# A change to a kernel

A Trainium2 kernel in Tile. Each change is traced through the code before it is run; then its result is given, and at the end why.

## The inputs

From the reference program:

~~~python
D_MODEL = 1024
BATCH = 1
SEQ = 2048
DEPTH = 2
CTX_LEN = 256
GRID_W = 64
HG_HEADS = 4
HG_DK = 64
HG_DV = 64
HG_W = HG_HEADS * HG_DV
MLA_HEADS = 4
MLA_NOPE = 128
MLA_ROPE = 64
MLA_DV = 128
MLA_Q_RANK = 256
MLA_KV_RANK = 128
MLA_QK = MLA_NOPE + MLA_ROPE
MLA_W = MLA_HEADS * MLA_DV
MLA_SCALE = MLA_QK ** -0.5
GLA_HEADS = 4
GLA_DK = 32
GLA_DV = 64
GLA_GATE_RANK = 16
GLA_TAU = 16.0
GLA_W = GLA_HEADS * GLA_DV
MIX_W = HG_W + MLA_W + GLA_W
CHUNK = 64
Q_BLOCK = 128
ROPE_BASE = 10000.0
ROPE_FREQS = MLA_ROPE // 4
NORM_EPS = 1e-6
FORGET_MIN = 1e-6
DEEPNORM_ALPHA = (2 * DEPTH) ** 0.25
DEEPNORM_BETA = (8 * DEPTH) ** -0.25
IN_SPLITS = (HG_HEADS * HG_DK, HG_HEADS * HG_DK, HG_HEADS * HG_DK, HG_W, HG_W,
             MLA_Q_RANK, MLA_KV_RANK, MLA_ROPE, MLA_W,
             GLA_HEADS * GLA_DK, GLA_HEADS * GLA_DK, GLA_W, GLA_GATE_RANK, GLA_GATE_RANK, GLA_W)
IN_W = sum(IN_SPLITS)
kernel_name = "hymba_hgrn2_mla_gla_prefix_trunk"
F32 = jnp.float32
def setup_inputs(seed: int = 0) -> dict:
    key = jax.random.key(seed)
    ks = jax.random.split(key, 19)
    def nrm(k, shape, s):
        return jax.random.normal(k, shape, F32) * s
    D = D_MODEL
    return {
        "x": nrm(ks[0], (BATCH, SEQ, D), 1.0),
        "c": nrm(ks[1], (BATCH, D), 1.0),
        "ctx": nrm(ks[2], (BATCH, CTX_LEN, D), 1.0),
        "c_ctx": nrm(ks[3], (D,), 1.0),
        "w_mod": nrm(ks[4], (DEPTH, D, 3 * D), 0.5 * D ** -0.5),
        "b_mod": nrm(ks[5], (DEPTH, 3 * D), 0.02),
        "w_in": nrm(ks[6], (DEPTH, D, IN_W), D ** -0.5),
        "w_out": nrm(ks[7], (DEPTH, MIX_W, D), DEEPNORM_BETA * MIX_W ** -0.5),
        "ln_g": 1.0 + nrm(ks[8], (DEPTH, D), 0.02),
        "ln_b": nrm(ks[9], (DEPTH, D), 0.02),
        "hg_lb_logits": nrm(ks[10], (DEPTH, 2, HG_HEADS * HG_DK), 0.5),
        "hg_norm_g": 1.0 + nrm(ks[11], (DEPTH, HG_DV), 0.02),
        "mla_q_norm_g": 1.0 + nrm(ks[12], (DEPTH, MLA_Q_RANK), 0.02),
        "mla_kv_norm_g": 1.0 + nrm(ks[13], (DEPTH, MLA_KV_RANK), 0.02),
        "mla_w_uq": nrm(ks[14], (DEPTH, MLA_Q_RANK, MLA_HEADS * MLA_QK), MLA_Q_RANK ** -0.5),
        "mla_w_ukv": nrm(ks[15], (DEPTH, MLA_KV_RANK, MLA_HEADS * (MLA_NOPE + MLA_DV)),
                          MLA_KV_RANK ** -0.5),
        "gla_w_a2": nrm(ks[16], (DEPTH, 2, GLA_GATE_RANK, GLA_HEADS * GLA_DK),
                         GLA_GATE_RANK ** -0.5),
        "gla_b_a": nrm(ks[17], (DEPTH, 2, GLA_HEADS * GLA_DK), 0.1),
        "gla_norm_g": 1.0 + nrm(ks[18], (DEPTH, GLA_DV), 0.02),
    }
def setup_inputs(seed=0):
    import zlib
    import numpy as np
    out = dict(_drawn_inputs(seed))
    spreads = {}
    factors = {'ctx': 8.0,
     'c_ctx': 8.0,
     'b_mod': 8.0,
     'hg_lb_logits': 8.0,
     'hg_norm_g': 8.0,
     'mla_q_norm_g': 8.0,
     'mla_kv_norm_g': 8.0,
     'mla_w_uq': 8.0,
     'mla_w_ukv': 3.131,
     'gla_w_a2': 6.224,
     'gla_b_a': 8.0,
     'gla_norm_g': 8.0}
    for name, (base, spread) in spreads.items():
        noise = np.random.default_rng([zlib.crc32(name.encode()), seed]).standard_normal(out[name].shape)
        drawn = base * np.exp(spread * noise) if base else spread * noise
        out[name] = __import__('jax').numpy.asarray(drawn.astype(out[name].dtype))
    for name, factor in factors.items():
        out[name] = (out[name] * factor).astype(out[name].dtype)
    return out
~~~

## The kernel

This version passes the check below. Parts that the changes do not touch are left out, as marked.

~~~python
from contextlib import ExitStack
import concourse.bass as bass
import concourse.tile as tile
from concourse import mybir
from concourse.masks import make_identity
F32 = mybir.dt.float32
F32R = mybir.dt.float32r
U8 = mybir.dt.uint8
AF = mybir.ActivationFunctionType
ALU = mybir.AluOpType
AX = mybir.AxisListType
PSUM = bass.MemoryType.PSUM
DRAM = bass.MemoryType.DRAM
P = 128
D = 1024
KD = D // P
CTX = 256
NCT = CTX // P
DEPTH = 2
TCOLS = 1024
NCOLS = 2016
ALPHA = float((2 * DEPTH) ** 0.25)
# ... lines 23 to 29 stand in the diff
        pd[1] = parts
    return bass.AP(ap.tensor, ap.offset + offset, [pd] + [list(d) for d in dims])
class Route:
    def __init__(self, make, *groups):
# ... lines 34 to 38 left out
    def tile(self, shape, dtype, tag=None, bufs=1, name=None):
        return self.pools[tag or name].tile(shape, dtype, tag=tag or name, bufs=bufs, name=name)
class Trunk:
    def __init__(self, ctx, tc, io, nlat):
        self.tc = tc
        self.nc = tc.nc
        self.io = io
# ... lines 46 to 51 stand in the diff
        self.constants()
    def pool(self, ctx, psum=False):
        self.npool += 1
        kw = dict(space=PSUM) if psum else {}
        return ctx.enter_context(self.tc.tile_pool(name=f"pool{self.npool}", bufs=1, reuse_waits="tile", **kw))
    def split(self, hi, lo, src, hi_eng="act", lo_eng="dve"):
        nc = self.nc
        if hi_eng == "act":
            nc.scalar.copy(hi, src)
        else:
            nc.vector.tensor_copy(hi, src)
        if lo_eng == "pool":
            nc.gpsimd.tensor_tensor(lo, src, hi, op=ALU.subtract)
        else:
            nc.vector.tensor_tensor(lo, src, hi, op=ALU.subtract)
    def rsqrt(self, pool, v, n, name):
        r = pool.tile([P, n], F32, tag=name, name=name)
        self.nc.gpsimd.tensor_tensor(r, v, self.mhalf[:, :n], op=ALU.pow)
        return r
    def constants(self):
# ... lines 72 to 83 stand in the diff
            nc.sync.dma_start(out=mf, in_=io["lmask"])
            nc.vector.tensor_copy(self.mask, mf)
    def scratch(self, l):
        d, c, nt = self.dpool, self.cpool, self.nt
        S = {}
# ... lines 89 to 102 stand in the diff
        nc, io, c = self.nc, self.io, self.cpool
        cs = c.tile([P, 2, KD], F32, name="cs")
        nc.sync.dma_start(out=cs[:, 0], in_=io["c"][0].rearrange("(k p) -> p k", p=P))
        nc.sync.dma_start(out=cs[:, 1], in_=io["c_ctx"].rearrange("(k p) -> p k", p=P))
        self.sc = c.tile([P, KD, 2], F32, name="sc")
        nc.scalar.activation(self.sc.rearrange("p k i -> p i k"), cs, AF.Sigmoid)
        nc.vector.tensor_mul(self.sc, self.sc, cs.rearrange("p i k -> p k i"))
    def mod_first(self, S, R, ps, first):
        nc, io = self.nc, self.io
        pm = [ps.tile([2, 512], F32, tag="pj", bufs=4, name="pm") for _ in range(4)]
# ... lines 113 to 121 left out
        row = R.tile([2, 2 * D], F32, tag="srow", name="mrow")
        pt = ps.tile([P, 2 * KD, 2], F32, tag="tz", name="pmt")
# ... lines 124 to 186 left out
        lb = c.tile([P, 4], F32, name="lb")
        nc.vector.tensor_tensor(lb, lg[:, 0], lg[:, 1], op=ALU.add)
        nc.vector.tensor_tensor(lb, lb, lg[:, 0], op=ALU.subtract)
        nc.vector.tensor_scalar(lb, lb, 0.0, 1.0, op0=ALU.max, op1=ALU.min)
        oml = c.tile([P, 4], F32, name="oml")
# ... lines 192 to 295 left out
    GROUPS = ([(TCOLS + 1536, 224), (TCOLS + 1760, 256)] + [(256 * g, 256) for g in range(4)]
              + [(TCOLS + 256 * g, 256) for g in range(6)])
    NGROUP = len(GROUPS)
    def group_weights(self, l, R, g, first=False):
        nc = self.nc
        c0, n = self.GROUPS[g]
# ... lines 302 to 310 left out
    def normed_pair(self, l, S, R, ps, pr, plain=False):
# ... lines 312 to 317 left out
            st = R.tile([P, 2, 6], F32, tag="st", bufs=2, name="st")
            for i in range(2):
                nc.vector.bn_stats(st[:, i, :], xt[:, i * 512:(i + 1) * 512])
            mv = R.tile([P, 2], F32, tag="mv", bufs=2, name="mv")
# ... lines 322 to 348 left out
    def split_pair(self, R, hf, hi_eng="dve"):
# ... lines 350 to 355 left out
    def group(self, l, S, R, ps, g, w, h, pairs):
        nc = self.nc
        c0, n = self.GROUPS[g]
        skip = l == DEPTH - 1 and (g in (1, 2) or g > 7)
        def natural(pr):
            pj = ps.tile([P, 2, 256], F32, tag="pj", bufs=4, name="pj")
            for j in range(2):
                tk = slice(j * P, (j + 1) * P)
                for k in range(KD):
                    for a, b in ((0, 0), (0, 1), (1, 0)):
                        nc.tensor.matmul(pj[:, j, :n], h[pr][a][:, k, tk], w[b][:, k, :n],
                                         start=(k == 0 and a + b == 0), stop=(k == KD - 1 and a == 1))
            return pj
        def transposed(pr):
            pj = ps.tile([P, 2, 256], F32, tag="pj", bufs=4, name="pj")
            for j in range(2):
                cs = slice(j * P, (j + 1) * P)
                for k in range(KD):
                    for a, b in ((0, 0), (1, 0), (0, 1)):
                        nc.tensor.matmul(pj[:, j, :], w[b][:, k, cs], h[pr][a][:, k, :],
                                         start=(k == 0 and a + b == 0), stop=(k == KD - 1 and b == 1))
# ... lines 377 to 391 stand in the diff
            elif g == 1:
# ... lines 393 to 425 stand in the diff
                    nc.vector.tensor_copy(o, pj)
                else:
                    nc.scalar.activation(o, pj, AF.Silu)
                    if g < 10:
                        gc = S["gcat"][:, (g - 8) * 256:(g - 7) * 256]
                        nc.vector.tensor_tensor(o, o, gc.unsqueeze(1).to_broadcast([P, 2, 256]), op=ALU.mult)
                dst = S["nat"][pr * 256:pr * 256 + 256, (g - 6) * 256:(g - 5) * 256]
                nc.sync.dma_start(out=dst.rearrange("(j p) n -> p j n", p=P), in_=o)
            yield
        if g == 0:
            self.gla_decay(S, R, xs, pairs)
    def rope(self, pool, out, src, t, per_tile):
# ... lines 438 to 446 left out
        ta = pool.tile([P, 4, 64], F32, tag="ropa", name="ropa")
        tb = pool.tile([P, 4, 64], F32, tag="ropb", name="ropb")
# ... lines 449 to 460 left out
        ss = pool.tile([P, 2], F32, tag="ss", bufs=2, name="ss")
# ... lines 462 to 465 left out
    def key_latents(self, S, pp, ps, pj, pr, xs):
# ... lines 467 to 485 left out
        pt = ps.tile([P, 4, P], F32, tag="tr", bufs=2, name="ptl")
# ... lines 487 to 491 left out
        tt = pp.tile([P, 4, P], F32, tag="ltt", bufs=2, name="ltt")
# ... lines 493 to 499 left out
        tk = slice(pr * 256, pr * 256 + 256)
        nc.sync.dma_start(out=S["kT"][:, :, tk], in_=tt.rearrange("p (c j) n -> p c (j n)", c=2))
        nc.sync.dma_start(out=S["kN"][:, t:t + 2, :], in_=cn)
    def query_latents(self, S, pp, ps, pj, pr):
# ... lines 504 to 509 left out
        pt = ps.tile([P, 2, 2, P], F32, tag="tr", bufs=2, name="ptl")
        for b in range(2):
            for j in range(2):
                nc.tensor.transpose(pt[:, b, j, :], cn[:, j, b * P:(b + 1) * P], self.ident)
        tt = pp.tile([P, 2, 256], F32, tag="ltt", bufs=2, name="ltt")
        nc.scalar.copy(tt, pt.rearrange("p b j n -> p b (j n)"))
        nc.sync.dma_start(out=S["cqT"][:, :, pr * 256:pr * 256 + 256], in_=tt)
    def gla_decay(self, S, pp, xs, pairs):
        nc = self.nc
        n = len(pairs)
        for d in range(2):
            x = xs[:, d, :n, :]
            a = pp.tile([P, 3, 256], F32, tag="gab", name="gab")[:, :n, :]
            nc.vector.scalar_tensor_tensor(out=a, in0=x, scalar=-1.0, in1=x, op0=ALU.mult, op1=ALU.max)
            nc.scalar.activation(a, a, AF.Exp, scale=-1.0)
# ... lines 525 to 734 stand in the diff
        cq = ap.tile([P, 2, 256], F32, tag="cq", bufs=2, name="cq")
        nc.sync.dma_start(out=cq, in_=S["cqT"][:, :, t * P:t * P + 256])
        ch = ap.tile([P, 2, 256], F32R, tag="cqh", name="cqh")
        cl = ap.tile([P, 2, 256], F32R, tag="cql", name="cql")
        self.split(ch, cl, cq)
        G["qh"], G["ql"] = [], []
        for hp in range(2):
            qh = ap.tile([P, 2, 256], F32R, tag="qh", bufs=4, name="qh")
            ql = ap.tile([P, 2, 256], F32R, tag="ql", bufs=4, name="ql")
            pq = aps.tile([P, 2, 256], F32, tag="mi", name="pq")
# ... lines 745 to 755 left out
        for j in range(2):
            pr = aps.tile([P, 256], F32, tag="mi", name="pr")
            tk = slice(j * P, (j + 1) * P)
# ... lines 759 to 764 left out
            src = pr.rearrange("p (h f) -> p h f", h=4)
# ... lines 766 to 770 left out
            pt = aps.tile([P, 4, P], F32, tag="mi", name="ptq")
            for h in range(4):
                nc.tensor.transpose(pt[:, h, :], qn[:, h].rearrange("p i f -> p (i f)"), self.ident)
            rh = ap.tile([P, 4, P], F32R, tag="rh", bufs=3, name="rh")
            rl = ap.tile([P, 4, P], F32R, tag="rl", bufs=3, name="rl")
            self.split(rh, rl, pt)
            G["rh"].append(rh)
            G["rl"].append(rl)
        return G
    def attend(self, S, K, ap, aps, G, t, j):
        nc = self.nc
        nk = CTX if t < NCT else self.nt
        nch = nk // P
# ... lines 784 to 790 stand in the diff
                h = 2 * hp + i
                sx = ap.tile([P, self.nt], F32, tag="sx", bufs=3, name="sx")
                mx = ap.tile([P, 8], F32, tag="mx", bufs=2, name="mx")
                nb = 0
                for s in range(0, nk, 512):
                    n = min(512, nk - s)
                    pss = aps.tile([P, 512], F32, tag="s", bufs=2, name="pss")
                    ks = slice(s, s + n)
                    nc.tensor.matmul(pss[:, :n], G["qh"][hp][:, i, tk], K["cth"][:, ks], start=True, stop=False)
                    nc.tensor.matmul(pss[:, :n], G["qh"][hp][:, i, tk], K["ctl"][:, ks], start=False, stop=False)
                    nc.tensor.matmul(pss[:, :n], G["ql"][hp][:, i, tk], K["cth"][:, ks], start=False, stop=False)
                    nc.tensor.matmul(pss[:, :n], G["rh"][j][:, h, :], K["ks"][:, ks], start=False, stop=False)
                    nc.tensor.matmul(pss[:, :n], G["rl"][j][:, h, :], K["ks"][:, ks], start=False, stop=True)
# ... lines 804 to 806 left out
                nm = ap.tile([P, 1], F32, tag="nm", bufs=2, name="nm")
# ... lines 808 to 829 left out
                pt = aps.tile([P, 2, 2, P], F32, tag="pt", bufs=2, name="ptp")
# ... lines 831 to 842 left out
            po = aps.tile([P, 2, P], F32, tag="mi", name="poa")
# ... lines 844 to 852 left out
    def mix(self, l, S):
        nc = self.nc
        with ExitStack() as ctx:
            rp = self.pool(ctx)
# ... lines 857 to 859 left out
            with self.tc.high_priority(offset=self.AHEAD):
                K = {nm: ap.tile([P, self.nt], F32R, name=nm) for nm in ("cth", "ctl", "ks", "cnh", "cnl")}
                src = (S["kT"][:, 0, :], S["kT"][:, 1, :], S["kN"].rearrange("p t n -> p (t n)"))
# ... lines 863 to 865 left out
                for i in range(3):
                    if i == 1:
                        G = self.query_group(S, ap, ps, order[0])
                    for s in range(0, self.nt, 512):
                        n = min(512, self.nt - s)
                        ks = slice(s, s + n)
                        w = ap.tile([P, 512], F32, tag="cq", bufs=2, name="kraw")[:, :n]
                        (nc.scalar if i % 2 else nc.sync).dma_start(out=w, in_=src[i][:, ks])
                        if i == 1:
                            nc.scalar.copy(K["ks"][:, ks], w)
                            nc.vector.tensor_tensor(K["ks"][64:128, ks], w[64:128, :], K["ks"][64:128, ks],
                                                    op=ALU.subtract)
# ... lines 878 to 886 stand in the diff
                    for j in range(2):
                        if j == 1 and i + 1 < len(order):
                            nxt = self.query_group(S, ap, ps, order[i + 1])
                        yield from self.attend(S, K, ap, ps, G, t + j, j)
                    G = nxt
            def recurrence():
# ... lines 893 to 908 stand in the diff
            for _ in att:
                pass
    def output(self, l, S):
        nc, io = self.nc, self.io
        last = l == DEPTH - 1
        with ExitStack() as ctx:
# ... lines 915 to 925 left out
            src = io["w_out"][l].rearrange("(k p) n -> p k n", p=P)
            for k in range(KD):
                w = R.tile([P, D], F32, tag="yt", bufs=2, name="woraw")
                nc.sync.dma_start(out=w, in_=src[:, k, :])
                for i, ws in enumerate((wh, wl)):
                    tag, n = ("woa", 11) if 2 * k + i < 11 else ("wob", 5)
                    ws.append(R.tile([P, D], F32R, tag=tag, bufs=n, name="wo"))
# ... lines 933 to 951 left out
            for t in tiles:
# ... lines 953 to 961 left out
                for n in range(2):
                    cs = slice(n * 512, (n + 1) * 512)
# ... lines 964 to 972 left out
                mv = R.tile([P, 2], F32, tag="mvo", bufs=2, name="mvo")
                nc.vector.bn_aggr(mv, st)
                ve = R.tile([P, 1], F32, tag="veo", bufs=2, name="veo")
                nc.vector.tensor_scalar(ve, mv[:, 1:2], EPS, None, op0=ALU.add)
                rs = self.rsqrt(R, ve, 1, "rso")
                dst = io["out"][0][(t - NCT) * P:(t - NCT + 1) * P, :] if last else self.xs_next[rows, :]
                parts = 2 if last and t == tiles[-1] else 1
                zs = [slice(i * D // parts, (i + 1) * D // parts) for i in range(parts)]
                for cs in zs:
                    nc.vector.scalar_tensor_tensor(out=z[:, cs], in0=z[:, cs], scalar=mv[:, 0:1], in1=lng[:, cs],
                                                   op0=ALU.subtract, op1=ALU.mult)
                for cs in zs:
                    nc.vector.scalar_tensor_tensor(out=z[:, cs], in0=z[:, cs], scalar=rs, in1=lnb[:, cs],
                                                   op0=ALU.mult, op1=ALU.add)
                    nc.sync.dma_start(out=dst[:, cs], in_=z[:, cs])
    AHEAD = 600
# ... lines 989 to 995 stand in the diff
        S = [self.scratch(l) for l in range(DEPTH)]
        self.silu_columns()
        for l in range(DEPTH):
            self.project(l, S[l], S[1] if l == 0 else None)
            self.mix(l, S[l])
            if l < DEPTH - 1:
                self.xs_next = self.dpool.tile([self.nt, D], F32, name=f"xs{l}")
            self.output(l, S[l])
            if l < DEPTH - 1:
                self.xs = self.xs_next
def host_arrays(i):
# ... lines 1007 to 1012 left out
    col = {n: np.arange(cuts[j], cuts[j + 1]) for j, n in enumerate(names)}
    def heads(a, b):
        r = []
        for e in range(2):
            for s in range(4):
                h, src = (2 * s + e, a) if s < 2 else (2 * e + s - 2, b)
# ... lines 1019 to 1028 left out
    lb = g["hg_lb_logits"].reshape(depth, 2, 2, 128)
# ... lines 1030 to 1034 left out
    cs, sn = np.cos(ang).astype(f), np.sin(ang).astype(f)
    j = np.arange(64)
    masks = []
    for lv in range(6):
        c = 1 << lv
        same = (j[:, None] // (2 * c)) == (j[None, :] // (2 * c))
        masks.append(same & ((j[:, None] // c) != (j[None, :] // c)))
    mask = np.stack(masks, 1).astype(np.float32)
# ... lines 1043 to 1061 left out
def build(nc, arrays, nlat):
    io = {}
    for name, a in arrays.items():
        io[name] = nc.dram_tensor(f"in_{name}_dram", a.shape, mybir.dt.from_np(a.dtype), kind="ExternalInput").ap()
    io["out"] = nc.dram_tensor("out_0_dram", (1, nlat, D), F32, kind="ExternalOutput").ap()
# ... lines 1067 to 1076 left out
~~~

## The check

Each version is built for the chip and then run in the instruction-level simulator with its race detector on. The run must end, and the outputs must be finite and agree with the reference within bounds. A version can fail by a data race, a semaphore race, a deadlock, NaN or inf, wrong values, a read of memory that it has not written, or a refusal by the build. The simulator fills memory that was never written with NaN and refuses most reads of bytes that still belong to an earlier tile. Tile gives a tile its slot at its first write; tiles of one tag take their slots in the order in which the code first writes them, while other ready work may be reordered; a deadlock over slots is found when the kernel is built.

## Change 1, to the kernel above

~~~diff
--- before.py
+++ after.py
@@ -23,7 +23,8 @@
 SCALE = float(192.0 ** -0.5)
 EPS = 1e-6
 FMIN = 1e-6
-SEG = 128
+SEG = 256
+NCH = SEG // 64
 def view(ap, offset, dims, parts=None):
     pd = list(ap.ap[0])
     if parts is not None:
@@ -46,6 +47,7 @@
         self.nlat = nlat
         self.nt = CTX + nlat
         self.ntiles = self.nt // P
+        self.npairs = self.ntiles // 2
         self.cpool = ctx.enter_context(tc.tile_pool(name="cpool", bufs=1))
         self.npool = 0
         self.dpool = ctx.enter_context(tc.tile_pool(name="dpool", bufs=1, space=DRAM))
@@ -72,12 +74,12 @@
         nc, io, c = self.nc, self.io, self.cpool
         self.ident = c.tile([P, P], F32, name="ident")
         make_identity(nc, self.ident)
-        self.mhalf = c.tile([P, 8], F32, name="mhalf")
+        self.mhalf = c.tile([P, 16], F32, name="mhalf")
         nc.vector.memset(self.mhalf, -0.5)
         self.hm = c.tile([P, 2], F32, name="hm")
         for r in range(4):
             for i in range(2):
-                nc.vector.memset(self.hm[32 * r:32 * r + 32, i:i + 1], float(32.0 ** -0.5) if r % 2 == i else 0.0)
+                nc.vector.memset(self.hm[32 * r:32 * r + 32, i:i + 1], 1.0 if r % 2 == i else 0.0)
         self.mask = c.tile([P, 6, 64], U8, name="mask")
         with self.tc.tile_pool(name="cm", bufs=1) as cm:
             mf = cm.tile([P, 6, 64], F32, name="mf")
@@ -89,14 +91,14 @@
         S["scT"] = c.tile([P, KD, 2], F32, name=f"scT{l}")
         S["shT"] = c.tile([P, KD, 2], F32, name=f"shT{l}")
         S["gate"] = d.tile([2, D], F32, name=f"gate{l}")
-        S["F"] = d.tile([P, self.ntiles, 2, 3, SEG], F32, name=f"dF{l}")
-        S["K"] = d.tile([P, self.ntiles, 2, 3, SEG], F32, name=f"dK{l}")
-        S["Q"] = d.tile([P, self.ntiles, 4 * SEG], F32, name=f"dQ{l}")
+        S["F"] = d.tile([P, self.npairs, 2, 3, SEG], F32, name=f"dF{l}")
+        S["K"] = d.tile([P, self.npairs, 2, 3, SEG], F32, name=f"dK{l}")
+        S["Q"] = d.tile([P, self.npairs, 3, SEG], F32, name=f"dQ{l}")
         S["nat"] = d.tile([nt, 1536], F32, name=f"dnat{l}")
         S["cqT"] = d.tile([P, 2, nt], F32, name=f"dcq{l}")
         S["kT"] = d.tile([P, 2, nt], F32, name=f"dkT{l}")
         S["kN"] = d.tile([P, self.ntiles, P], F32, name=f"dkN{l}")
-        S["sb"] = d.tile([P, self.ntiles, 2, 3, 64], F32, name=f"dsb{l}")
+        S["sb"] = d.tile([P, self.npairs, NCH, 3, 64], F32, name=f"dsb{l}")
         S["y"] = d.tile([nt, D], F32, name=f"dy{l}")
         return S
     def silu_columns(self):
@@ -377,15 +379,12 @@
             return pj
         def stage():
             return R.tile([P, 2, 256], F32, tag="stg", bufs=4, name="stg")
-        def by_tile(o):
-            return o.rearrange("p j (b n) -> p b j n", b=2)
         if g == 0:
             xs = R.tile([P, 2, 3, 256], F32, tag="gxs", name="gxs")
         for i, pr in enumerate(pairs):
             if skip and 2 * pr < NCT:
                 yield
                 continue
-            tt = slice(2 * pr, 2 * pr + 2)
             pj = transposed(pr) if 2 <= g < 6 else natural(pr)
             if g == 0:
                 self.key_latents(S, R, ps, pj, pr, xs[:, :, i, :])
@@ -393,33 +392,29 @@
                 self.query_latents(S, R, ps, pj, pr)
             elif g == 2:
                 o = stage()
-                nc.scalar.activation(by_tile(o), pj.rearrange("p b (j n) -> p b j n", j=2), AF.Silu)
-                nc.sync.dma_start(out=S["Q"][:, tt, 0:2 * SEG], in_=o)
+                nc.scalar.activation(o, pj, AF.Silu)
+                nc.sync.dma_start(out=S["Q"][:, pr, 0:2, :], in_=o)
             elif g < 5:
                 d = g - 3
-                o, o2 = stage(), stage()
-                src = pj.rearrange("p b (j n) -> p b j n", j=2)
-                nc.scalar.activation(by_tile(o), src, AF.Sigmoid)
-                nc.scalar.activation(by_tile(o2), src, AF.Sigmoid, scale=-1.0)
+                f, k = stage(), stage()
+                nc.scalar.activation(f, pj, AF.Sigmoid)
+                nc.scalar.activation(k, pj, AF.Sigmoid, scale=-1.0)
                 if l > 0:
                     for b in range(2):
                         col = 2 * d + b
-                        f, k = by_tile(o)[:, b], by_tile(o2)[:, b]
-                        nc.vector.tensor_scalar(f, f, S["oml"][:, col:col + 1], S["lb"][:, col:col + 1],
+                        nc.vector.tensor_scalar(f[:, b], f[:, b], S["oml"][:, col:col + 1], S["lb"][:, col:col + 1],
                                                 op0=ALU.mult, op1=ALU.add)
-                        nc.vector.tensor_scalar(k, k, S["oml"][:, col:col + 1], None, op0=ALU.mult)
-                nc.vector.tensor_scalar(o, o, FMIN, None, op0=ALU.max)
-                for nm, src in (("F", o), ("K", o2)):
-                    nc.sync.dma_start(out=S[nm][:, tt, d, 0:2, :].rearrange("p j b n -> p j (b n)"), in_=src)
+                        nc.vector.tensor_scalar(k[:, b], k[:, b], S["oml"][:, col:col + 1], None, op0=ALU.mult)
+                nc.vector.tensor_scalar(f, f, FMIN, None, op0=ALU.max)
+                for nm, src in (("F", f), ("K", k)):
+                    nc.sync.dma_start(out=S[nm][:, pr, 1 - d, 0:2, :], in_=src)
             elif g == 5:
-                o, o2 = stage(), stage()
-                for i in range(2):
-                    nc.scalar.mul(view(o[:], 64 * i, [[SEG, 4], [1, 64]]),
-                                  pj[:, 0].rearrange("p (c n) -> p c n", n=64), self.hm[:, i:i + 1])
-                nc.sync.dma_start(out=S["Q"][:, tt, 2 * SEG:4 * SEG], in_=o)
-                nc.scalar.copy(o2[:, 1], pj[:, 1])
+                o = stage()
+                nc.scalar.mul(o[:, 0], pj[:, 0], float(32.0 ** -0.5))
+                nc.scalar.copy(o[:, 1], pj[:, 1])
+                nc.sync.dma_start(out=S["Q"][:, pr, 2, :], in_=o[:, 0])
                 for d in range(2):
-                    nc.sync.dma_start(out=S["K"][:, tt, d, 2, :], in_=o2[:, 1].rearrange("p (j n) -> p j n", j=2))
+                    nc.sync.dma_start(out=S["K"][:, pr, d, 2, :], in_=o[:, 1])
             else:
                 o = stage()
                 if g < 8:
@@ -525,210 +520,211 @@
             nc.scalar.activation(a, a, AF.Ln, bias=1.0)
             nc.vector.scalar_tensor_tensor(out=a, in0=x, scalar=0.0, in1=a, op0=ALU.min, op1=ALU.subtract)
             nc.scalar.activation(a, a, AF.Exp, scale=1.0 / 16.0)
-            dst = S["F"][:, 2 * pairs[0]:2 * pairs[-1] + 2, d, 2, :]
-            nc.sync.dma_start(out=dst, in_=a.rearrange("p i (j n) -> p (i j) n", j=2))
+            nc.sync.dma_start(out=S["F"][:, pairs[0]:pairs[-1] + 1, 1 - d, 2, :], in_=a)
     def head_rows(self, h):
         e, s = divmod(h, 4)
         if s < 2:
             return slice(s * P + 64 * e, s * P + 64 * e + 64), slice(64 * e, 64 * e + 64), s, h
         r = 64 * e + 32 * (s - 2)
         return slice(2 * P + r, 2 * P + r + 32), slice(r, r + 32), 2, h
-    def chunk_products(self, rp, rps, kT, vt, name):
-        nc = self.nc
-        pk = rps.tile([P, 3, P], F32, tag="mi", name="pk")
+    def chunk_products(self, rp, rps, kT, vt):
+        nc = self.nc
+        kn = rp.tile([P, 2, 3 * P], F32, tag="km", bufs=2, name="kn")
+        for j in range(2):
+            pk = rps.tile([P, 3, P], F32, tag="mi", name="pk")
+            for b in range(3):
+                nc.tensor.transpose(pk[:, b, :], kT[:, b, j * P:(j + 1) * P], self.ident)
+            nc.scalar.copy(kn[:, j], pk.rearrange("p b n -> p (b n)"))
+        pu = rps.tile([P, 2, 512], F32, tag="R", name="pu")
+        for j in range(2):
+            for s in range(4):
+                for e, c in ((0, 0), (1, 1), (1, 0), (0, 1)):
+                    ksl, rows, blk, vb = self.head_rows(4 * e + s)
+                    cs = slice(64 * c, 64 * c + 64)
+                    o = 192 * j + 64 * blk
+                    nc.tensor.matmul(pu[rows, c, o:o + 64], kn[cs, j, ksl], vt[cs, j, vb * 64:vb * 64 + 64],
+                                     start=True, stop=True, tile_position=(64 * c, rows.start))
+        return pu[:, :, 0:384].rearrange("p c (j n) -> p c j n", j=2)
+    def advance(self, to, st, tt, ch, pu):
         for b in range(3):
-            nc.tensor.transpose(pk[:, b, :], kT[:, b, :], self.ident)
-        kn = rp.tile([P, 3 * P], F32, tag="kn", bufs=2, name="kn")
-        nc.scalar.copy(kn, pk.rearrange("p b n -> p (b n)"))
-        pu = [rps.tile([P, 192], F32, tag="R", bufs=2, name=name) for _ in range(2)]
-        for s in range(4):
-            for e, c in ((0, 0), (1, 1), (1, 0), (0, 1)):
-                ksl, rows, blk, vb = self.head_rows(4 * e + s)
-                cs = slice(64 * c, 64 * c + 64)
-                nc.tensor.matmul(pu[c][rows, blk * 64:blk * 64 + 64], kn[cs, ksl],
-                                 vt[cs, vb * 64:vb * 64 + 64], start=True, stop=True,
-                                 tile_position=(64 * c, rows.start))
-        return pu
+            self.nc.vector.scalar_tensor_tensor(
+                out=to[:, b, :], in0=st[:, b, :], scalar=tt[:, b, ch:ch + 1],
+                in1=pu[:, ch % 2, ch // 2, b * 64:b * 64 + 64], op0=ALU.mult, op1=ALU.add)
+    def pair_rows(self, nat, p, c0, c1):
+        return nat[p * SEG:(p + 1) * SEG, c0:c1].rearrange("(j p) n -> p j n", p=P)
     def back_states(self, S, rp, rps):
         nc = self.nc
-        st = rp.tile([P, 2, 3, 64], F32, tag="sbt", bufs=2, name="stb")
-        nc.vector.memset(st[:, 1], 0.0)
-        for t in list(range(NCT))[::-1] + list(range(NCT, self.ntiles))[::-1]:
-            tk = slice(t * P, (t + 1) * P)
-            f = rp.tile([P, 1 + 3 * SEG], F32, tag="fa", bufs=2, name="bf")
+        st = rp.tile([P, 3, 64], F32, tag="sc", bufs=2, name="stc")
+        nc.vector.memset(st, 0.0)
+        L3 = 3 * SEG
+        ncp = NCT // 2
+        for p in list(range(ncp))[::-1] + list(range(ncp, self.npairs))[::-1]:
+            f = rp.tile([P, 1 + L3], F32, tag="fa", name="bf")
             nc.gpsimd.memset(f[:, 0:1], 0.0)
-            nc.sync.dma_start(out=f[:, 1:].rearrange("p (b n) -> p b n", b=3), in_=S["F"][:, t, 1])
-            k = rp.tile([P, 3, SEG], F32, tag="ka", bufs=2, name="bk")
-            nc.sync.dma_start(out=k, in_=S["K"][:, t, 1])
-            vt = rp.tile([P, 512], F32, tag="vg", bufs=2, name="bv")
-            nc.sync.dma_start(out=vt, in_=S["nat"][tk, 0:512])
-            pe = rp.tile([P, 3 * SEG], F32, tag="qa", name="bpe")
-            nc.vector.tensor_tensor_scan(pe, f[:, 0:3 * SEG], self.reset, 0.0, op0=ALU.mult, op1=ALU.max)
-            tt = rp.tile([P, 3, SEG // 64], F32, tag="btt", bufs=2, name="btt")
-            last = [[SEG, 3], [64, SEG // 64]]
+            nc.sync.dma_start(out=f[:, 1:].rearrange("p (b n) -> p b n", b=3), in_=S["F"][:, p, 0])
+            k = rp.tile([P, 3, SEG], F32, tag="ka", name="bk")
+            nc.sync.dma_start(out=k, in_=S["K"][:, p, 0])
+            vt = rp.tile([P, 2, 512], F32, tag="vg", name="bv")
+            nc.sync.dma_start(out=vt, in_=self.pair_rows(S["nat"], p, 0, 512))
+            pe = rp.tile([P, L3], F32, tag="qa", name="bpe")
+            for b in range(3):
+                bs = slice(b * SEG, (b + 1) * SEG)
+                nc.vector.tensor_tensor_scan(pe[:, bs], f[:, bs], self.reset, 0.0, op0=ALU.mult, op1=ALU.max)
+            tt = rp.tile([P, 3, NCH], F32, tag="btt", bufs=2, name="btt")
+            last = [[SEG, 3], [64, NCH]]
             nc.vector.tensor_tensor(tt, view(pe[:], 63, last), view(f[:], 64, last), op=ALU.mult)
             kf = k.rearrange("p b n -> p (b n)")
             nc.vector.tensor_tensor(kf, kf, pe, op=ALU.mult)
-            pu = self.chunk_products(rp, rps, k, vt, "pub")
-            nxt = rp.tile([P, 2, 3, 64], F32, tag="sbt", bufs=2, name="stb")
-            for c, to in ((1, st[:, 0]), (0, nxt[:, 1])):
-                for b in range(3):
-                    nc.vector.scalar_tensor_tensor(
-                        out=to[:, b, :], in0=st[:, 1, b, :] if c else st[:, 0, b, :], scalar=tt[:, b, c:c + 1],
-                        in1=pu[c][:, b * 64:b * 64 + 64], op0=ALU.mult, op1=ALU.add)
-            nc.sync.dma_start(out=S["sb"][:, t], in_=st)
-            st = nxt
-            yield
+            pu = self.chunk_products(rp, rps, k, vt)
+            sb = rp.tile([P, NCH, 3, 64], F32, tag="sbt", bufs=2, name="stb")
+            nc.scalar.copy(sb[:, NCH - 1], st)
+            for ch in range(NCH)[::-1]:
+                to = sb[:, ch - 1] if ch else rp.tile([P, 3, 64], F32, tag="sc", bufs=2, name="stc")
+                self.advance(to, sb[:, ch], tt, ch, pu)
+            st = to
+            nc.sync.dma_start(out=S["sb"][:, p], in_=sb)
+            yield 1.0
     def recur(self, l, S, rp, rps):
         nc = self.nc
         L3 = 3 * SEG
-        L4 = 4 * SEG
-        st = rp.tile([P, 3, 64], F32, tag="sf", bufs=4, name="stf")
+        st = rp.tile([P, 3, 64], F32, tag="sc", bufs=2, name="stc")
         nc.vector.memset(st, 0.0)
-        for t in range(self.ntiles):
-            tk = slice(t * P, (t + 1) * P)
-            need = l < DEPTH - 1 or t >= NCT
-            fa = rp.tile([P, 2, 3, SEG], F32, tag="fa", bufs=2, name="fa")
-            nc.sync.dma_start(out=fa, in_=S["F"][:, t])
-            ka = rp.tile([P, 2, 3, SEG], F32, tag="ka", bufs=2, name="ka")
-            nc.sync.dma_start(out=ka, in_=S["K"][:, t])
-            vt = rp.tile([P, 1024], F32, tag="vg", bufs=2, name="vg")
+        for p in range(self.npairs):
+            need = l < DEPTH - 1 or p >= NCT // 2
+            fa = rp.tile([P, 2, 3, SEG], F32, tag="fa", name="fa")
+            nc.sync.dma_start(out=fa, in_=S["F"][:, p])
+            ka = rp.tile([P, 2, 3, SEG], F32, tag="ka", name="ka")
+            nc.sync.dma_start(out=ka, in_=S["K"][:, p])
             nv = 1024 if need else 512
-            nc.sync.dma_start(out=vt[:, :nv], in_=S["nat"][tk, 0:nv])
+            vt = rp.tile([P, 2, 1024], F32, tag="vg", name="vg")
+            nc.sync.dma_start(out=vt[:, :, :nv], in_=self.pair_rows(S["nat"], p, 0, nv))
+            acc = None
             if need:
-                qs = rp.tile([P, L4], F32, tag="qs", bufs=2, name="qs")
-                nc.sync.dma_start(out=qs, in_=S["Q"][:, t])
-                sbt = rp.tile([P, 2, 3, 64], F32, tag="sbt", bufs=2, name="sbt")
-                nc.sync.dma_start(out=sbt, in_=S["sb"][:, t])
-                qa = rp.tile([P, 2, L4], F32, tag="qa", name="qa")
-                for d in range(2):
-                    nc.vector.tensor_tensor(qa[:, 1 - d, 0:2 * SEG], qs[:, 0:2 * SEG],
-                                            fa[:, d, 0:2, :].rearrange("p b n -> p (b n)"), op=ALU.mult)
-                    pat = [[SEG, 2], [64, 2], [1, 64]]
-                    nc.vector.tensor_tensor(view(qa[:, 1 - d], 2 * SEG, pat), view(qs[:], 2 * SEG, pat),
-                                            view(fa[:, d, 2], 0, [[64, 2], [0, 2], [1, 64]]), op=ALU.mult)
+                qs = rp.tile([P, 3, SEG], F32, tag="qs", name="qs")
+                nc.sync.dma_start(out=qs, in_=S["Q"][:, p])
+                sbt = rp.tile([P, NCH, 3, 64], F32, tag="sbt", bufs=2, name="sbt")
+                nc.sync.dma_start(out=sbt, in_=S["sb"][:, p])
+                v2 = rp.tile([P, NCH, 256], F32, tag="v2", name="v2")
+                for e in range(2):
+                    nc.sync.dma_start(out=v2[64 * e:64 * e + 64],
+                                      in_=S["nat"][p * SEG:(p + 1) * SEG, 256 * e:256 * e + 256].rearrange(
+                                          "(c j) n -> j c n", c=NCH))
+                qa = rp.tile([P, 2, L3], F32, tag="qa", name="qa")
+                nc.vector.tensor_tensor(qa, qs.rearrange("p b n -> p (b n)").unsqueeze(1).to_broadcast([P, 2, L3]),
+                                        fa.rearrange("p d b n -> p d (b n)"), op=ALU.mult)
                 ksum = rp.tile([P, 3, SEG], F32, tag="km", bufs=2, name="ksum")
                 nc.vector.tensor_tensor(ksum, ka[:, 0], ka[:, 1], op=ALU.add)
-                acc = rp.tile([P, 512], F32, tag="acc", bufs=2, name="acc")
-                v2 = rp.tile([P, 2, 256], F32, tag="v2", bufs=2, name="v2")
-                for e in range(2):
-                    nc.sync.dma_start(out=v2[64 * e:64 * e + 64],
-                                      in_=S["nat"][tk, 256 * e:256 * e + 256].rearrange("(c j) n -> j c n", c=2))
+                acc = rp.tile([P, 2, 512], F32, tag="acc", name="acc")
+                self.level_scores(rps, ksum, qs, 1, -1, acc)
+                yield 2.5 / 8
             ta = fa
-            for lv in range(-1, 6):
-                c = 1 if lv < 0 else 1 << lv
-                if need:
-                    if lv < 0:
-                        km = ksum
-                    else:
-                        km = rp.tile([P, 3, SEG], F32, tag="km", bufs=2, name="km")
-                        nc.scalar.copy(km.rearrange("p b (a d c) -> p (b a) d c", d=2, c=c),
-                                       view(ka[:], 0, [[2 * c, L3 // (2 * c)], [L3 + c, 2], [1, c]]))
-                    self.level_scores(rps, km, qs if lv < 0 else qa, c, lv, acc)
-                if lv < 0:
-                    continue
+            for lv in range(6):
+                c = 1 << lv
                 nb = L3 // (2 * c)
                 lt = L3 // c
                 kap, tap = ka[:], ta[:]
+                if need:
+                    km = rp.tile([P, 3, SEG], F32, tag="km", bufs=2, name="km")
+                    for d in range(2):
+                        blk = [[2 * c, nb], [1, c]]
+                        nc.scalar.copy(view(km[:], c * d, blk), view(kap, L3 - d * (L3 - c), blk))
+                    self.level_scores(rps, km, qa, c, lv, acc)
                 if lv < 5 and need:
-                    kv = view(kap, 0, [[2 * c, nb], [L3 + c, 2], [1, c]])
-                    nc.vector.tensor_tensor(kv, kv, view(tap, 1, [[2, nb], [lt - 1, 2], [0, c]]), op=ALU.mult)
+                    kv = view(kap, c, [[2 * c, nb], [L3 - c, 2], [1, c]])
+                    nc.vector.tensor_tensor(kv, kv, view(tap, 0, [[2, nb], [lt + 1, 2], [0, c]]), op=ALU.mult)
                 else:
-                    kv = view(kap, 0, [[2 * c, nb], [1, c]])
-                    nc.vector.tensor_tensor(kv, kv, view(tap, 1, [[2, nb], [0, c]]), op=ALU.mult)
+                    kv = view(kap, L3, [[2 * c, nb], [1, c]])
+                    nc.vector.tensor_tensor(kv, kv, view(tap, lt + 1, [[2, nb], [0, c]]), op=ALU.mult)
                 if need:
-                    qap = qa[:]
-                    nq = SEG // (2 * c)
-                    for d in range(2):
-                        q0 = d * (L4 + c)
-                        tb = lt + 1 if d == 0 else 0
-                        qv = view(qap, q0, [[2 * c, 2 * nq], [1, c]])
-                        nc.vector.tensor_tensor(qv, qv, view(tap, tb, [[2, 2 * nq], [0, c]]), op=ALU.mult)
-                        q0, tb = q0 + 2 * SEG, tb + 2 * (SEG // c)
-                        if c == 1:
-                            parts = [(0, [SEG, 2], [64, 2], [2, 32], 0, [64, 2], [0, 2], [2, 32])]
-                        elif c == 32:
-                            parts = [(0, [SEG, 2], [64, 2], [1, 32], 0, [2, 2], [0, 2], [0, 32])]
-                        else:
-                            parts = [(SEG * i, [64, 2], [2 * c, 32 // c], [1, c],
-                                      (64 // c) * i, [0, 2], [2, 32 // c], [0, c]) for i in range(2)]
-                        for pt in parts:
-                            qv = view(qap, q0 + pt[0], pt[1:4])
-                            nc.vector.tensor_tensor(qv, qv, view(tap, tb + pt[4], pt[5:8]), op=ALU.mult)
-                tn = rp.tile([P, 2, 3, SEG // (2 * c)], F32, tag=f"t{lv}", name=f"t{lv}")
-                nc.vector.tensor_tensor(tn.rearrange("p d b n -> p (d b n)"), view(tap, 0, [[2, 2 * nb]]),
-                                        view(tap, 1, [[2, 2 * nb]]), op=ALU.mult)
+                    qv = view(qa[:], 0, [[2 * c, nb], [L3 + c, 2], [1, c]])
+                    nc.vector.tensor_tensor(qv, qv, view(tap, 1, [[2, nb], [lt - 1, 2], [0, c]]), op=ALU.mult)
+                tn = rp.tile([P, 1024] if lv == 0 else [P, 2 * nb], F32, tag=f"t{lv}", name=f"t{lv}")[:, :2 * nb]
+                nc.vector.tensor_tensor(tn, view(tap, 0, [[2, 2 * nb]]), view(tap, 1, [[2, 2 * nb]]), op=ALU.mult)
                 ta = tn
-            pu = self.chunk_products(rp, rps, ka[:, 0], vt, "puf")
-            sts = []
-            for c in range(2):
-                sts.append(st)
-                nst = rp.tile([P, 3, 64], F32, tag="sf", bufs=4, name="stf")
-                for b in range(3):
-                    nc.vector.scalar_tensor_tensor(
-                        out=nst[:, b, :], in0=st[:, b, :], scalar=ta[:, 0, b, c:c + 1],
-                        in1=pu[c][:, b * 64:b * 64 + 64], op0=ALU.mult, op1=ALU.add)
-                st = nst
+                if need:
+                    yield 2.5 / 8
+            ta = ta.rearrange("p (d b n) -> p d b n", d=2, b=3)
+            pu = self.chunk_products(rp, rps, ka[:, 1], vt)
+            sf = rp.tile([P, NCH - 1, 3, 64], F32, tag="sf", name="stf")
+            sts = [st]
+            for ch in range(NCH):
+                to = sf[:, ch] if ch + 1 < NCH else rp.tile([P, 3, 64], F32, tag="sc", bufs=2, name="stc")
+                self.advance(to, sts[-1], ta[:, 1], ch, pu)
+                sts.append(to)
+            st = sts[-1]
             if need:
-                self.chunk_outputs(S, rp, rps, t, acc, qa, v2, vt, sbt, sts)
-            yield
+                self.chunk_outputs(S, rp, rps, p, acc, qa, v2, vt, sbt, sts)
+            yield 2.5 / 8 if need else 2.5
     def level_scores(self, rps, km, q, c, lv, acc):
         nc = self.nc
-        pa = rps.tile([P, 512], F32, tag="R", bufs=2, name="pa")
-        for sl in range(3):
-            n = 128 if sl == 2 else 64
-            for ch in range(2):
-                tk = ch * 64
-                o = sl * SEG + ch * n
-                po = ch * 256 + sl * 64
+        pa = rps.tile([P, 2, 512], F32, tag="R", name="pa")
+        todo = []
+        for ch in range(NCH):
+            tk = slice(64 * ch, 64 * ch + 64)
+            for sl in range(4):
+                n, b = (64, sl) if sl < 2 else (32, 2)
                 for e in range(2):
-                    rows = slice(64 * e, 64 * e + 64)
+                    r = 64 * e if sl < 2 else 64 * e + 32 * (sl - 2)
+                    rows = slice(r, r + n)
                     if lv < 0:
-                        mv = q[rows, o:o + n]
+                        mv = q[rows, b, tk]
                     else:
-                        mv = view(q[rows], o, [[2 * c, n // (2 * c)], [4 * SEG + c, 2], [1, c]])
-                    nc.tensor.matmul(pa[rows, po:po + n], km[rows, sl, tk:tk + 64], mv, start=True, stop=True,
-                                     tile_position=(64 * e, 64 * e))
+                        mv = view(q[rows], b * SEG + 64 * ch, [[2 * c, 32 // c], [3 * SEG + c, 2], [1, c]])
+                    po = 128 * ch + 64 * (sl // 2)
+                    todo.append((sl // 2, pa[64 * e:64 * e + 64, sl % 2, po:po + 64], km[rows, b, tk], mv, (r, 64 * e)))
+        for part in range(2):
+            for g, out, w, mv, pos in todo:
+                if g == part:
+                    nc.tensor.matmul(out, w, mv, start=True, stop=True, tile_position=pos)
         if lv < 0:
             nc.scalar.copy(acc, pa)
         else:
-            nc.vector.copy_predicated(acc.rearrange("p (s i) -> p s i", i=64),
-                                      self.mask[:, lv, :].unsqueeze(1).to_broadcast([P, 8, 64]),
-                                      pa.rearrange("p (s i) -> p s i", i=64))
-    def chunk_outputs(self, S, rp, rps, t, acc, qa, v2, vt, sbt, sts):
-        nc = self.nc
-        po = [rps.tile([P, 256], F32, tag="R", bufs=2, name="po") for _ in range(2)]
+            nc.vector.copy_predicated(acc.rearrange("p e (s i) -> p (e s) i", i=64),
+                                      self.mask[:, lv, :].unsqueeze(1).to_broadcast([P, 16, 64]),
+                                      pa.rearrange("p e (s i) -> p (e s) i", i=64))
+    def chunk_outputs(self, S, rp, rps, p, acc, qa, v2, vt, sbt, sts):
+        nc = self.nc
+        qm = []
+        for i in range(2):
+            m = rp.tile([P, 2, SEG], F32, tag="km", bufs=2, name="qm")
+            nc.scalar.mul(m, qa.rearrange("p d (b n) -> p d b n", b=3)[:, :, 2], self.hm[:, i:i + 1])
+            qm.append(m)
+        po = rps.tile([P, 2, 512], F32, tag="R", name="po")
         quads = ((0, 0), (1, 1), (1, 0), (0, 1))
-        for sl in range(4):
-            for e, c in quads:
-                rows = slice(64 * e, 64 * e + 64)
-                nc.tensor.matmul(po[e][64 * c:64 * c + 64, sl * 64:sl * 64 + 64],
-                                 acc[rows, c * 256 + sl * 64:c * 256 + sl * 64 + 64],
-                                 v2[rows, c, sl * 64:sl * 64 + 64], start=(sl == 0), stop=False,
-                                 skip_group_check=True, tile_position=(64 * e, 64 * c))
-        for sl in range(4):
-            b = min(sl, 2)
-            for d in range(2):
+        for j in range(2):
+            for sl in range(4):
                 for e, c in quads:
                     rows = slice(64 * e, 64 * e + 64)
-                    o = sl * SEG + 64 * c if sl < 2 else 2 * SEG + SEG * c + 64 * (sl - 2)
-                    sv = sbt[rows, c, b, :] if d == 0 else sts[c][rows, b, :]
-                    nc.tensor.matmul(po[e][64 * c:64 * c + 64, sl * 64:sl * 64 + 64], qa[rows, d, o:o + 64], sv,
-                                     start=False, stop=(d == 1 and sl == 3), skip_group_check=True,
-                                     tile_position=(64 * e, 64 * c))
-        o = rp.tile([P, 512], F32, tag="o", bufs=2, name="o")
-        for e in range(2):
-            nc.scalar.copy(o[:, e * 256:e * 256 + 256], po[e])
-        sq = rp.tile([P, 512], F32, tag="sq", name="sq")
-        nc.scalar.activation(sq, o, AF.Square)
-        ss = rp.tile([P, 8], F32, tag="rss", bufs=2, name="rss")
+                    o = 256 * j + 64 * sl
+                    oa = 128 * (2 * j + c) + 64 * (sl // 2)
+                    nc.tensor.matmul(po[64 * c:64 * c + 64, e, o:o + 64], acc[rows, sl % 2, oa:oa + 64],
+                                     v2[rows, 2 * j + c, sl * 64:sl * 64 + 64], start=(j == 0 and sl == 0), stop=False,
+                                     skip_group_check=True, tile_position=(64 * e, 64 * c))
+        for j in range(2):
+            for sl in range(4):
+                for d in range(2):
+                    for e, c in quads:
+                        rows = slice(64 * e, 64 * e + 64)
+                        ch, b, o = 2 * j + c, min(sl, 2), 256 * j + 64 * sl
+                        tk = slice(64 * ch, 64 * ch + 64)
+                        q = qm[sl - 2][rows, d, tk] if sl > 1 else qa[rows, d, sl * SEG + 64 * ch:sl * SEG + 64 * ch + 64]
+                        sv = sbt[rows, ch, b, :] if d == 0 else sts[ch][rows, b, :]
+                        nc.tensor.matmul(po[64 * c:64 * c + 64, e, o:o + 64], q, sv, start=False,
+                                         stop=(d == 1 and sl == 3 and j == 1), skip_group_check=True,
+                                         tile_position=(64 * e, 64 * c))
+        o = rp.tile([P, 2, 512], F32, tag="acc", name="o")
+        nc.scalar.copy(o.rearrange("p j (e n) -> p e j n", e=2), po.rearrange("p e (j n) -> p e j n", j=2))
+        sq = rp.tile([P, 1024], F32, tag="t0", name="sq")
+        of = o.rearrange("p j n -> p (j n)")
+        nc.scalar.activation(sq, of, AF.Square)
+        ss = rp.tile([P, 16], F32, tag="rss", name="rss")
         nc.vector.tensor_reduce(ss, sq.rearrange("p (h d) -> p h d", d=64), axis=AX.X, op=ALU.add)
         nc.vector.tensor_scalar(ss, ss, 1.0 / 64, EPS, op0=ALU.mult, op1=ALU.add)
-        r = self.rsqrt(rp, ss, 8, "rrs")
-        o3 = o.rearrange("p (h d) -> p h d", d=64)
-        nc.vector.tensor_tensor(o3, o3, r.unsqueeze(2).to_broadcast([P, 8, 64]), op=ALU.mult)
-        nc.vector.tensor_mul(o, o, vt[:, 512:1024])
-        nc.sync.dma_start(out=S["y"][t * P:(t + 1) * P, 0:512], in_=o)
+        r = self.rsqrt(rp, ss, 16, "rrs")
+        o3 = of.rearrange("p (h d) -> p h d", d=64)
+        nc.vector.tensor_tensor(o3, o3, r.unsqueeze(2).to_broadcast([P, 16, 64]), op=ALU.mult)
+        nc.vector.tensor_mul(o, o, vt[:, :, 512:1024])
+        nc.sync.dma_start(out=self.pair_rows(S["y"], p, 0, 512), in_=o)
     def query_group(self, S, ap, aps, t):
         nc = self.nc
         G = {}
@@ -784,7 +780,7 @@
         tk = slice(j * P, (j + 1) * P)
         mg = ap.tile([P, 512], F32, tag="mg", bufs=2, name="mg")
         nc.sync.dma_start(out=mg, in_=S["nat"][t * P:(t + 1) * P, 1024:1536])
-        ym = ap.tile([P, 512], F32, tag="ym", bufs=2, name="ym")
+        ym = ap.tile([P, 512], F32, tag="ym", name="ym")
         for hp in range(2):
             pexp, rinv = [], []
             for i in range(2):
@@ -878,9 +874,9 @@
                         else:
                             hi, lo = ("cth", "ctl") if i == 0 else ("cnh", "cnl")
                             self.split(K[hi][:, ks], K[lo][:, ks], w)
-            self.reset = rp.tile([P, 3 * SEG], F32, name="reset")
+            self.reset = rp.tile([P, SEG], F32, name="reset")
             nc.gpsimd.memset(self.reset, 0.0)
-            nc.gpsimd.memset(view(self.reset[:], 0, [[64, 3 * SEG // 64]]), 1.0)
+            nc.gpsimd.memset(view(self.reset[:], 0, [[64, NCH]]), 1.0)
             def attention(G):
                 for i, t in enumerate(order):
                     nxt = None
@@ -893,16 +889,17 @@
                 yield from self.back_states(S, rp, ps)
                 yield from self.recur(l, S, rp, ps)
             att, rec = attention(G), recurrence()
-            total = self.ntiles * (1 + self.PACE)
+            total = self.npairs * 3.5
             cost = [(self.CHEAP if t == 0 else 1.0) for t in order for _ in range(4)]
             end = max(sum(cost) - self.LEAD, 1.0)
-            steps, done, spent = 0, 0.0, 0.0
+            done, spent = 0.0, 0.0
             for c in cost:
                 spent += c
-                while steps < 2 * self.ntiles and done < spent * total / end:
-                    next(rec, None)
-                    done += 1 if steps < self.ntiles else self.PACE
-                    steps += 1
+                while done < spent * total / end:
+                    w = next(rec, None)
+                    if w is None:
+                        break
+                    done += w
                 next(att, None)
             for _ in rec:
                 pass
@@ -989,7 +986,6 @@
     LEAD = 2
     WHEN = 2
     CHEAP = 0.3
-    PACE = 2.5
     EARLY = 1000
     def run(self):
         self.xs = None
~~~

### Trace

1. The hunks, in order.
- `SEG` goes from 128 to 256, `NCH` = 4, `npairs` = 2304/256 = 9.
- `mhalf` widens to 16 columns; `hm` becomes a 0/1 mask.
- DRAM `F`, `K`, `Q`, `sb` are indexed by pair.
- `group` and `gla_decay` store direction d at `1 - d`; GLA q is scaled by 32^-0.5 and left unmasked.
- `chunk_products`, `advance`, `back_states`, `recur`: tag "R" becomes one two-bank tile; "sc" is new; `kn` moves to "km"; most tags drop to bufs=1.
- `level_scores`: 32-row matmuls at rows 0/32/64/96.
- `chunk_outputs`: `qm` on "km", `o` on "acc", `sq` on "t0".
- `ym` bufs=1; `reset` is [P,256]; pacing uses yielded weights.

2. Is the direction swap carried through? Forward (g=3, d=0) lands at index 1, backward at 0; `gla_decay` also writes `1 - d`. `back_states` reads `S["F"][:, p, 0]`; `recur` uses `ka[:, 1]` and `ta[:, 1]`. In `chunk_outputs`, `qa[rows, 0]` pairs with `sbt`, both backward. Consistent.

3. Level views, L3 = 768; index 0 (backward) starts at 0, forward at L3 in `ka`, `qa` and at `lt` in `ta`.
- `km`: d=0 copies from offset 768 (forward first halves) to 0; d=1 copies from 768-(768-c) = c (backward second halves) to c. Every element is written.
- `kv`: offsets c and L3 meet `tap` offsets 0 and lt+1, so backward second half × backward first total, forward first half × forward second total, as before.
- `qv`: offsets 0 and L3+c meet `tap` 1 and lt, so backward first half × backward second total, forward second half × forward first total.
- lv=0: nb=384, highest `qv` index 766+769 = 1535 of 1536. lv=3: c=8, nb=48, `ta` has 192 columns, lt=96. lv=5: nb=12, `tn` has 24 = 2·3·4 columns, fitting the rearrange.
The algebra matches the earlier version.

4. `back_states`. Each scan starts from 0.0 on `f[:, bs]`, shifted one by the zeroed column; `reset` is 1 at 0, 64, 128, 192, so the product restarts per chunk. The last `f` read for `tt` is 64+512+192 = 768 of 769. `sb[:, 3]` is copied from `st`, ch=3,2,1 write `sb[:, 2..0]`, ch=0 writes a new "sc" tile. All four slices exist before the DMA.

5. `pu`. Chunk ch = 2j+c lands in bank c at columns 192j+64·blk; `advance` reads `pu[:, ch % 2, ch // 2, ...]`. s=0,1 fill 64 rows per e, s=2,3 fill 32 rows each at 0, 32, 64, 96. Columns 0..383 are complete on 128 partitions. Row tile 64c writes bank c only.

6. Can row tiles of `pa` collide? The Trainium skill, "PSUM — Partial Sum Buffer", states that two TensorE writes from different row tiles of one tiling mode into one bank × quadrant raise an error, and that matmuls start and complete in program order.
- Part 0 (64 rows): r=0 writes partitions 0-63, r=64 writes 64-127, banks 0 and 1.
- Part 1 (32 rows): r=0 bank 0 low, r=64 bank 0 high, r=32 bank 1 low, r=96 bank 1 high.
Inside a part each bank × quadrant has one row tile, which `sl % 2` arranges. At the boundary bank 1 low passes from rows 0-63 to rows 32-63: another tile size on overlapping rows, and `if g == part` issues all of part 0 first. The stated condition is not met; this boundary remains the thinnest point.

7. Are those operands legal? The Trainium skill, "TensorE: Matmul & The Clock Gate", allows tile positions 0/32/64/96 equal to the operands' start partitions. `km[rows]` and `mv` start at r, the output at 64e, `pos` = (r, 64e). At c=32 `mv` is 1×2×32 = 64 columns. `po = 128*ch + 64*(sl//2)` covers 0..511 and equals `oa` in `chunk_outputs`, so `nc.scalar.copy(acc, pa)` reads written data only.

8. Written-bits in `po`. `start=(j == 0 and sl == 0)` fires once per (e, c), clearing bank e on the quadrants of 64c. The other seven column blocks find clear bits and overwrite; the second loop accumulates. No later start touches the bank. `o[j, 256e+n]` = `po[e, 256j+n]` gives token 128j+64c+row, head 4e+sl, which `v2` (columns 256e+64·sl) and `pair_rows` share. `qm[sl-2]` zeroes the other GLA head of the 64 rows; the scale is applied once, at g=5.

9. Slots.
- "R" (1): `pa`×7, `pu`, `po`; each is read out before the next, and `po` needs only `sts`, finished once `pu` is consumed. Two banks, as before.
- "km" (2): `ksum`, six `km`, `kn`, `qm`×2; `kn` is freed by the `pu` matmuls, so both `qm` fit.
- "acc" (1): `o` is written after the matmuls that read `acc`.
- "t0" (1): last read at lv=1, long before `sq`.
- "sc" (2): pair p holds `st` and the new state; pair p+1 takes the slot freed by pair p's outputs.
- "mi": `pk` is written and copied with no yield between.
- `ym`: writer and store are in lines left out.
No cycle appears in the printed lines.

10. Unwritten DRAM? In the last layer pair 0 skips g=1, 2 and g>7. `need` is false for p=0, so `Q` is not read, and `vt[:, :, :512]` covers what `chunk_products` uses. `sb` is written for all nine pairs.

11. SBUF bytes per partition in `rp`. Before: sbt 3072, fa 6144, ka 6144, vg 8192, qa 4096, kn 3072, sf 3072, qs 4096, km 3072, acc 4096, v2 4096, t0-t5 3024, o 4096, sq 2048, reset 1536 = 59856. After: sc 1536, sbt 6144, fa 6144, ka 6144, vg 8192, qa 6144, km 6144, sf 2304, qs 3072, v2 4096, acc 4096, t0 4096, t1-t5 2976, reset 1024 = 62112. `ym` returns 2048; small tiles add about 110. Net growth is near 320 bytes. The attention tiles are partly left out, so the total cannot be formed.

12. Pacing: 9×1.0 plus 9×(8×2.5/8) = 31.5 = 9×3.5; `None` breaks the loop and both generators are drained afterwards.

13. Weighing. No step led to a certain fault. Possible ones, by order met: a build refusal over the 320 extra bytes or the 32-row fp32 tiles, then a bank conflict at the part boundary. The riskiest new access is the 32-row write into `pa`, closed by the bank index `sl % 2` and `if g == part`. The version is expected to pass.

Verdict before the run: it passes the check (chance of passing: 66 in 100).

### Result

The version passed the check. It also gave the right result on a Trainium2 chip.

## Why change 1 passed

A near version failed with a data race:

~~~text
PsumBankConflict: PSUM bank conflict (core 0): PE WRITE(pa_11055) and the earlier PE WRITE(pa_11055) both use PSUM bank 1, partitions 64-95, and nothing orders them: the earlier instruction is PE instruction #7098 and engine PE is only synchronized with PE instructions through #7081. PSUM collision: two Tensor Engine matmuls from different row tiles (stationary operands at SBUF partitions 0 and 32, tiling mode 32x64) write the same PSUM bank quadrant (partitions 64-127 and 64-127) without ordering. The PE array runs different row tiles of one tiling mode concurrently; on trn2 this is NRT error 1004 (PSUM_COLLISION) at 4 or more fp32 columns per matmul and silently wrong sums at 1-2 columns.
[cut]
~~~

From that version to this one (the hunks that bear on the fault; 3 others are left out):

~~~diff
--- before.py
+++ after.py
@@ -651,28 +656,25 @@
                 self.chunk_outputs(S, rp, rps, p, acc, qa, v2, vt, sbt, sts)
             yield 2.5 / 8 if need else 2.5
-    QUADS = ((0, 0), (1, 0), (0, 1), (1, 1))
-    def slot_rows(self, e, sl):
-        if sl < 2:
-            return slice(64 * e, 64 * e + 64), sl
-        r = 64 * e + 32 * (sl - 2)
-        return slice(r, r + 32), 2
     def level_scores(self, rps, km, q, c, lv, acc):
         nc = self.nc
         pa = rps.tile([P, 2, 512], F32, tag="R", name="pa")
-        for j in range(2):
+        todo = []
+        for ch in range(NCH):
+            tk = slice(64 * ch, 64 * ch + 64)
             for sl in range(4):
-                for e, ch in self.QUADS:
-                    if sl > 1:
-                        ch = ch ^ (sl - 2)
-                    x = e ^ ch
-                    rows, b = self.slot_rows(e, sl)
-                    o = 128 * j + 64 * ch
+                n, b = (64, sl) if sl < 2 else (32, 2)
+                for e in range(2):
+                    r = 64 * e if sl < 2 else 64 * e + 32 * (sl - 2)
+                    rows = slice(r, r + n)
                     if lv < 0:
-                        mv = q[rows, b, o:o + 64]
+                        mv = q[rows, b, tk]
                     else:
-                        mv = view(q[rows], b * SEG + o, [[2 * c, 32 // c], [3 * SEG + c, 2], [1, c]])
-                    po = 256 * j + 64 * sl
-                    nc.tensor.matmul(pa[64 * x:64 * x + 64, e, po:po + 64], km[rows, b, o:o + 64], mv,
-                                     start=True, stop=True, tile_position=(rows.start, 64 * x))
+                        mv = view(q[rows], b * SEG + 64 * ch, [[2 * c, 32 // c], [3 * SEG + c, 2], [1, c]])
+                    po = 128 * ch + 64 * (sl // 2)
+                    todo.append((sl // 2, pa[64 * e:64 * e + 64, sl % 2, po:po + 64], km[rows, b, tk], mv, (r, 64 * e)))
+        for part in range(2):
+            for g, out, w, mv, pos in todo:
+                if g == part:
+                    nc.tensor.matmul(out, w, mv, start=True, stop=True, tile_position=pos)
         if lv < 0:
             nc.scalar.copy(acc, pa)
@@ -683,26 +685,32 @@
     def chunk_outputs(self, S, rp, rps, p, acc, qa, v2, vt, sbt, sts):
         nc = self.nc
+        qm = []
+        for i in range(2):
+            m = rp.tile([P, 2, SEG], F32, tag="km", bufs=2, name="qm")
+            nc.scalar.mul(m, qa.rearrange("p d (b n) -> p d b n", b=3)[:, :, 2], self.hm[:, i:i + 1])
+            qm.append(m)
         po = rps.tile([P, 2, 512], F32, tag="R", name="po")
+        quads = ((0, 0), (1, 1), (1, 0), (0, 1))
         for j in range(2):
             for sl in range(4):
-                for e, c in self.QUADS:
-                    x = slice(64 * (e ^ c), 64 * (e ^ c) + 64)
+                for e, c in quads:
+                    rows = slice(64 * e, 64 * e + 64)
                     o = 256 * j + 64 * sl
-                    v = v2 if e else vt
-                    nc.tensor.matmul(po[64 * c:64 * c + 64, e, o:o + 64], acc[x, e, o:o + 64],
-                                     v[x, j, sl * 64:sl * 64 + 64], start=(j == 0 and sl == 0), stop=False,
-                                     skip_group_check=True, tile_position=(x.start, 64 * c))
+                    oa = 128 * (2 * j + c) + 64 * (sl // 2)
+                    nc.tensor.matmul(po[64 * c:64 * c + 64, e, o:o + 64], acc[rows, sl % 2, oa:oa + 64],
+                                     v2[rows, 2 * j + c, sl * 64:sl * 64 + 64], start=(j == 0 and sl == 0), stop=False,
+                                     skip_group_check=True, tile_position=(64 * e, 64 * c))
         for j in range(2):
             for sl in range(4):
                 for d in range(2):
-                    for e, c in self.QUADS:
-                        rows, b = self.slot_rows(e, sl)
-                        o = b * SEG + 128 * j + 64 * c
-                        ch = 2 * j + c
+                    for e, c in quads:
+                        rows = slice(64 * e, 64 * e + 64)
+                        ch, b, o = 2 * j + c, min(sl, 2), 256 * j + 64 * sl
+                        tk = slice(64 * ch, 64 * ch + 64)
+                        q = qm[sl - 2][rows, d, tk] if sl > 1 else qa[rows, d, sl * SEG + 64 * ch:sl * SEG + 64 * ch + 64]
                         sv = sbt[rows, ch, b, :] if d == 0 else sts[ch][rows, b, :]
-                        oo = 256 * j + 64 * sl
-                        nc.tensor.matmul(po[64 * c:64 * c + 64, e, oo:oo + 64], qa[rows, d, o:o + 64], sv,
-                                         start=False, stop=(d == 1 and sl == 3 and j == 1), skip_group_check=True,
-                                         tile_position=(rows.start, 64 * c))
+                        nc.tensor.matmul(po[64 * c:64 * c + 64, e, o:o + 64], q, sv, start=False,
+                                         stop=(d == 1 and sl == 3 and j == 1), skip_group_check=True,
+                                         tile_position=(64 * e, 64 * c))
         o = rp.tile([P, 2, 512], F32, tag="acc", name="o")
         nc.scalar.copy(o.rearrange("p j (e n) -> p e j n", e=2), po.rearrange("p e (j n) -> p e j n", j=2))
~~~

The weakest place was the new 32-row GLA matmuls into `pa`. The rule, in the Trainium skill's "PSUM — Partial Sum Buffer" and in the message: two TensorE writes from different row tiles of one tiling mode must not share a bank × quadrant unordered.

The line that keeps it is `pa[64 * e:64 * e + 64, sl % 2, po:po + 64]`. Of the 32-row tiles, row tiles 0 and 64 take bank index 0, row tiles 32 and 96 take index 1, and `e` separates the halves of each bank.

The near version wrote `pa[64 * x:64 * x + 64, e, po:po + 64]`. For e=0, `sl`=2 (rows 0-31) and `sl`=3 (rows 32-63) with `ch`=1 after `ch = ch ^ (sl - 2)` both write partitions 64-127 of one bank. That matches the message's partitions 0 and 32, mode 32x64; its bank 1 is likely `pa[:, 0]`. Its `chunk_outputs` also sent 32-row tiles to `po[..., e, ...]`, likely the same fault (not run); the masked 64-row `qm` removes it.

The vendor guide quoted on that page bars row tiles from a whole bank; the message says bank quadrant. This version relies on the quadrant reading, and its chip run was right.

The trace in hindsight. The forecast was right. Step 6 decided it: it listed the bank and partitions of each 32-row tile and named `sl % 2`.

Step 9 is false in "`po` needs only `sts`": its matmuls also read `acc`, `v2`, `qa`, `qm` and `sbt`. None of these closes a cycle.

Step 13 gave `if g == part` equal credit; the near version's message names two tiles of one mode. Step 8 checked written-bits in `po` but not its row tiles. Steps 9 (`ym`) and 11 rested on left-out lines. The result settles the space doubt, the 32-row tiles and the part boundary.

To carry over. When a change adds matmuls with different `tile_position` rows of one tile size, list row tile, PSUM bank and output partitions for each, and check that no bank × quadrant receives two row tiles without ordering.
